# A change to a kernel

A Trainium2 kernel in raw Bass. Each change is traced through the code before it is run; then its result is given, and at the end why.

## The inputs

From the reference program:

~~~python
D_MODEL = 1024
BATCH = 1
SEQ = 128
DEPTH = 2
DEC_BATCH = 1
DEC_SEQ = 256
PAST_LEN = 128
GRID_W = 64
ROPE_BASE = 10000.0
NORM_EPS = 1e-6
N_MIXERS = 2
N_ATTN_LAYERS = (DEPTH + 1) // 2
N_RET_LAYERS = DEPTH // 2
DA_HEADS = 8
DA_HEAD_DIM = 64
DA_V_DIM = 2 * DA_HEAD_DIM
DA_QK_WIDTH = DA_HEADS * 2 * DA_HEAD_DIM
DA_QBLOCK = 128
RET_HEADS = 4
RET_DK = D_MODEL // RET_HEADS
RET_DV = 2 * RET_DK
RET_CHUNK = 128
N_EXPERTS = 16
N_GROUPS = 4
EXPERTS_PER_GROUP = N_EXPERTS // N_GROUPS
TOP_K = 2
D_EXPERT = D_MODEL // 2
kernel_name = 'hybrid_diffattn_retention_groupmoe_denoise_step'
F32 = jnp.float32
~~~

The reference program's inputs, by name, type and shape:

~~~text
x_prompt: float32 [1, 128, 1024]
x_sample: float32 [1, 256, 1024]
cache_attn_k: float32 [1, 1, 128, 8, 2, 64]
cache_attn_v: float32 [1, 1, 128, 8, 128]
state_ret_fwd: float32 [1, 1, 4, 256, 512]
state_ret_bwd: float32 [1, 1, 4, 256, 512]
c: float32 [1, 1024]
c_ctx: float32 [1024]
w_ada: float32 [2, 1024, 6144]
b_ada: float32 [2, 6144]
norm_mix_g: float32 [2, 1024]
norm_ffn_g: float32 [2, 1024]
final_norm_g: float32 [1024]
da_w_qkv: float32 [1, 1024, 3072]
da_lambda_q1: float32 [1, 64]
da_lambda_k1: float32 [1, 64]
da_lambda_q2: float32 [1, 64]
da_lambda_k2: float32 [1, 64]
da_subln_g: float32 [1, 128]
da_w_o: float32 [1, 1024, 1024]
ret_w_qkv: float32 [1, 1024, 4096]
ret_w_gate_fwd: float32 [1, 1024, 2048]
ret_w_gate_bwd: float32 [1, 1024, 2048]
ret_decay_fwd: float32 [1, 4]
ret_decay_bwd: float32 [1, 4]
ret_w_o: float32 [1, 2048, 1024]
w_router: float32 [1024, 16]
router_bias: float32 [16]
moe_w_gate: float32 [2, 16, 1024, 512]
moe_w_up: float32 [2, 16, 1024, 512]
moe_w_down: float32 [2, 16, 512, 1024]
~~~

## The kernel

This version passes the check below. Parts that the changes do not touch are left out, as marked.

~~~python
import math
from contextlib import ExitStack
import numpy as np
import concourse.bass as bass
from concourse import mybir
P = 128
D = 1024
KT = D // P
NP_TOK, NS_TOK = 128, 256
TOK = NP_TOK + NS_TOK
TT = TOK // P
SEG = ((0, 0, NP_TOK), (1, NP_TOK, TOK))
# ... lines 13 to 17 left out
NE, NG, EPG = 16, 4, 4
BLK = 64
MAXOV = 2 * TOK // BLK
GROUPS = (0, 3, 1, 2)
OVB = BLK // 2
OVMAX = 2 * TOK // OVB
LAST = NE - EPG
def side_plan():
    pair = lambda e, i: [("comb", e, i, 4), ("comb", e, i + 4, 7)]
    turn = lambda i: [("turn", None, i, 2), ("turn", None, i + 1, 3)]
    plan = {(e, 2 * i + 1): pair(e - 1, i) for e in range(LAST + 1, NE) for i in range(4)}
# ... lines 29 to 35 left out
        for kind, e, kt, place in plan[at]:
# ... lines 37 to 42 left out
NB = 8
LAM_INIT = 0.8 - 0.6 * math.exp(-0.3 * 0)
BIG = 1e30
def shape_constants():
    def angles(width):
        nf = width // 4
        row = np.repeat(np.arange(NS_TOK // 64), 64).astype(np.float32)
        col = np.tile(np.arange(64), NS_TOK // 64).astype(np.float32)
        freqs = np.power(np.float32(10000.0), -np.arange(nf, dtype=np.float32) / np.float32(nf)).astype(np.float32)
        return np.concatenate([row[:, None] * freqs, col[:, None] * freqs], axis=-1).astype(np.float32).T
    part = np.arange(P)
    base = {
        "ident": np.eye(P, dtype=np.float32),
        "before": (part[:, None] < part[None, :]).astype(np.float32),
        "iota": np.broadcast_to(np.arange(1, BLK + OVB + 1, dtype=np.float32), (P, BLK + OVB)),
# ... lines 58 to 63 stand in the diff
    sign = np.where(part % 64 < 32, -1.0, 1.0).astype(np.float32)[:, None]
    att = {
        "swap": (part[:, None] == (part[None, :] ^ 32)).astype(np.float32),
        "cos": np.cos(a).astype(np.float32),
        "sin": (np.sin(a) * sign).astype(np.float32),
    }
    b = angles(RDK)
    ret = {"cos": np.cos(b).astype(np.float32), "sin": np.sin(b).astype(np.float32)}
    j, u = part[:, None].astype(np.float32), np.arange(NS_TOK, dtype=np.float32)[None, :]
    dist = {
        "rel_f": np.concatenate([np.maximum(u - j, 0), P - 1 - j], 1),
        "keep_f": np.concatenate([(u >= j) * 1.0, np.ones((P, 1))], 1),
        "rel_b": np.concatenate([np.maximum(P + j - u, 0), j], 1),
        "keep_b": np.concatenate([(u <= P + j) * 1.0, np.ones((P, 1))], 1),
        "q_f": np.broadcast_to(u + 1, (P, NS_TOK)),
        "q_b": np.broadcast_to(NS_TOK - u, (P, NS_TOK)),
    }
    return base, att, ret, dist
def pack(tables):
# ... lines 83 to 86 left out
    return np.ascontiguousarray(np.concatenate([np.asarray(t, np.float32) for t in tables.values()], 1)), places
# ... lines 88 to 91 left out
def plan_jobs():
# ... lines 93 to 98 left out
    def out_proj(kind, layer):
        rows = [(("shrow", layer, i), "act") for i in range(4)]
# ... lines 101 to 127 left out
    last = HEADS - 1
# ... lines 129 to 150 left out
def plan_units():
# ... lines 152 to 169 left out
                 (("rg", h, 1), ("rg", h, 1, TT - 1)), (("state", h), ("ro", h, TT - 1, 1))]
    rest += [(("rwo", n), ("rwo", 2 * n + 1)) for n in range(4)]
# ... lines 172 to 178 stand in the diff
    y_prompt, y_sample, new_k, new_v, new_sf, new_sb = outs
    base, att, ret, dist = shape_constants()
    base_np, base_at = pack(base)
# ... lines 182 to 187 left out
    dist_d = nc.inline_tensor(dist_np.astype(mybir.dt.np(BF)), name="distance_tables").ap()
# ... lines 189 to 203 left out
    with ctx:
        def sb(name, shape, dt=F):
            return ctx.enter_context(nc.sbuf_tensor(name, shape, dt))
        def sem(name):
            return ctx.enter_context(nc.semaphore(name))
# ... lines 209 to 212 left out
        base_sb = sb("base_sb", [P, base_np.shape[1]])
# ... lines 214 to 218 left out
        ada_rows = sb("ada_rows", [P, 2, 512])
# ... lines 220 to 233 left out
        rows0, rows1 = sq_row[:, 0:P], sq_row[0:25, P:2 * P]
# ... lines 235 to 245 left out
        def table(tile, at, name):
            return tile[:, at[name][0]:at[name][1]]
        ident = table(base_sb, base_at, "ident")
        before = table(base_sb, base_at, "before")
        iota = table(base_sb, base_at, "iota")
# ... lines 251 to 303 left out
            return by_kt(wr_["g"]) if layer else hT
        def roT(f):
            return sq[:, f, :] if f < KT else hT[:, f - KT, :]
# ... lines 307 to 319 stand in the diff
        selw = wm["selw"].rearrange("p (t n s) -> p t n s", t=TT, n=2)
        oselw = wm["late"][:, 0:TOK].rearrange("p (t n s) -> p t n s", t=TT, n=4)
        wT, wTo = wm["wT"], wm["late"][:, TOK:2 * TOK]
# ... lines 323 to 330 left out
        yg = [wm["yg"].rearrange("p (t d) -> p t d", t=TT), hT[:, :, :].rearrange("p k t -> p (k t)").rearrange("p (t d) -> p t d", t=TT)]
        wt_all = wm["wt"].rearrange("p (c t) -> p c t", c=2)
        shrow = wm["yg"][:, 0:2 * D].rearrange("p (c h f) -> p c h f", c=2, h=2)
        gdiag = wm["dg"].rearrange("p (k f) -> p k f", k=KT)
        spare = [(sq, wm["yg"][:, 2 * D:3 * D]), (hT, wm["yg"][:, 0:D])]
        ytok = sq[:, :, :].rearrange("p k t -> p (k t)").rearrange("p (t d) -> p t d", t=TT)
        def yo(i):
            return wm["htok"][:, 512 * i:512 * i + 512]
# ... lines 339 to 343 left out
        psum = ctx.enter_context(nc.psum_tensor("psum", [P, NB, 512], F))
# ... lines 345 to 368 left out
        M = []
        for l in range(DEPTH):
            M.append({n: sem(f"moe{l}_{n}") for n in (
                "chosen", "routed", "scores", "idx", "sel", "gathered", "xs", "gu", "silu", "gated",
# ... lines 373 to 378 stand in the diff
        def emptied(eng, name):
            who, n = evac_no[name]
            eng.wait_ge(evac[who], n)
# ... lines 382 to 385 left out
        def settle(eng, l):
            eng.sem_inc(M[l]["passed"], 1)
        def bank(name):
            return psum[:, job_no[name] % NB, :]
# ... lines 390 to 395 left out
        def y_rows(i):
            half, t = i // TT, i % TT
            return (y_prompt[0] if t == 0 else y_sample[0, P * (t - 1):P * t])[:, 512 * half:512 * half + 512]
        block = ctx.enter_context(nc.Block())
        @block.sync
        def _(sp):
            sp.dma_start(base_sb[:, :], base_d).then_inc(in_tab, 16)
            sp.dma_start(xtok[:, 0, :], ins["x_prompt"][0]).then_inc(in_x, 16)
            sp.dma_start(xtok[:, 1:TT, :], ins["x_sample"][0].rearrange("(t p) d -> p t d", p=P)).then_inc(in_x, 16)
# ... lines 405 to 432 left out
            def load(name):
                if prior_of[name] is not None:
# ... lines 435 to 437 left out
                    else:
                        _, l, r = prior
                        e, part = moe_unit(r)
                        sp.wait_ge(M[l]["down" if part == 2 else "T"], e + 1)
# ... lines 442 to 444 left out
            for name, _, _ in UNITS:
                if name[0] != "moe":
# ... lines 447 to 449 left out
                    if name == ("ada",) + ADA_UNITS[0]:
                        sp.dma_start(cktok, ins["cache_attn_k"][0, 0].rearrange("t h c d -> t (h c d)")).then_inc(in_ck, 16)
                        sp.dma_start(cvt, ins["cache_attn_v"][0, 0].rearrange("t h d -> t (h d)")).then_inc(in_ck, 16)
                    if name == ("rv", 0):
                        sp.wait_ge(M[0]["down"], NE)
# ... lines 455 to 465 left out
                def expert_load(r):
                    e, part = moe_unit(r)
                    to = slot(("moe", l, r)).rearrange("p (k n) -> p k n", k=4 if part == 2 else KT)
                    sp.dma_start(to, weights(e, part)).then_inc(slot_full[slot_of[("moe", l, r)]], 16)
# ... lines 470 to 483 left out
                for r in range(6, 3 * NE - 2):
                    e, part = moe_unit(r - 6)
                    sp.wait_ge(m["down" if part == 2 else "T"], e + 1)
# ... lines 487 to 492 left out
        def _(pe):
# ... lines 494 to 503 left out
            mm, tr = nc.tensor.matmul, nc.tensor.transpose
# ... lines 505 to 575 left out
            def shift_rows(l):
                for i in range(4):
                    b = open_job(("shrow", l, i))
                    c, half = i // 2, i % 2
# ... lines 580 to 584 left out
                pe.wait_ge(in_wr, 16 * 2 * NG)
# ... lines 586 to 737 left out
            def experts(l):
                m = M[l]
                finish_logits(l)
                stat(2 * l + 1)
                for i in range(2 * TT):
                    b = open_job(("htok", l, i))
                    half, t = i // TT, i % TT
                    for j in range(4):
                        last = tr(b[:, P * j:P * j + P], scaled(l)[:, 4 * half + j, P * t:P * t + P], ident)
# ... lines 747 to 749 left out
                Mt = v3("M", TT + 1)
                mm(b[:, 0:NE * (TT + 1)], before, wm["M"], start=True, stop=False)
                for t in range(TT):
                    last = mm(b[:, NE * (t + 1):NE * (TT + 1)], ones[:, :], Mt[:, t:t + 1, :].broadcast_to([P, TT - t, NE]),
                              start=False, stop=t == TT - 1)
                done(last)
                for i in range(2 * TT):
                    emptied(pe, ("htok", l, i))
                def gather(half, kts):
# ... lines 759 to 766 stand in the diff
                    if k in (6, 7):
                        pe.wait_ge(spare_full[k - 6], 32 * (l + 1))
# ... lines 769 to 773 left out
                    width = D if part == 2 else 512
                    return [slot(name)[:, width * i:width * i + width] for i in range(SLOT // width)]
                def overflow(e, wg, wu):
                    lo = pe.value_load(RT[l][0:1, e:e + 1], min_val=0, max_val=OVMAX)
                    hi = pe.value_load(RT[l][0:1, e + 1:e + 2], min_val=0, max_val=OVMAX)
                    ov = psum[:, 7, :]
                    with pe.If(lo < hi):
# ... lines 781 to 788 left out
                        with pe.Fori(lo, hi) as o:
                            pe.wait_ge(m["o_sel"], o + e + 1)
                            for t in range(TT):
                                for j in range(4):
                                    last = mm(ov[OVB * j:OVB * j + OVB, 0:QC], osel[:, t, :], htok[:, t, QC * j:QC * j + QC],
                                              start=t == 0, stop=t == TT - 1)
                            last.then_inc(m["o_gathered"], 1)
                            if e >= LAST:
                                for t in range(TT):
                                    last = tr(psum[:, 4, P * t:P * t + P], oselw[:, t].rearrange("p n s -> p (n s)"), ident)
# ... lines 799 to 823 left out
                            if e >= LAST:
                                pe.wait_ge(m["o_y"], o + 1)
                                pe.wait_ge(m["o_wT"], o + 1)
                                for k in range(2):
                                    for j in range(4):
                                        rows = slice(OVB * j, OVB * j + OVB)
                                        last = mm(psum[:, OBANK[j], 0:TOK], oy[rows, P * k:P * k + P], wTo[rows, :], start=True, stop=True)
# ... lines 831 to 834 left out
                def combine(e, kt, out):
                    rows = slice(BLK * (kt // 4), BLK * (kt // 4) + BLK)
                    return mm(out, ysb[rows, e % 2, P * (kt % 4):P * (kt % 4) + P], wT[rows, :], start=True, stop=True)
                def side_work(at):
                    for kind, e, kt, place, n, before_, _ in side.get(at, ()):
                        if before_:
                            pe.wait_ge(m["side_added"], before_)
                        if kind == "comb":
                            pe.wait_ge(m["y"], e + 3)
                            pe.wait_ge(m["wT"], e - LAST + 1)
                            last = combine(e, kt, psum[:, place, 0:TOK])
                        else:
                            pe.wait_ge(m["xs"], NE)
                            pe.wait_ge(m["ytok"], TT)
                            for t in range(TT):
# ... lines 850 to 858 stand in the diff
                        q = it * 2 + par
                        for x in range(2):
                            e = q * 2 + x
                            wg, wu = unit(e, 0), unit(e, 1)
                            for kt in range(KT):
                                if x == 0 and kt % 4 == 0:
                                    pe.wait_ge(m["xs"], q * 2 + kt // 4 + 1)
                                xk = xs[:, par, kt, BLK * x:BLK * x + BLK]
                                mm(psum[0:BLK, x, :], xk, wg[kt], start=kt == 0, stop=kt == KT - 1)
                                last = mm(psum[BLK:P, x, :], xk, wu[kt], start=kt == 0, stop=kt == KT - 1)
                                if kt == KT - 1:
                                    last.then_inc(m["gu"], 1)
# ... lines 871 to 880 stand in the diff
                                last = tr(psum[:, x, BLK * k:BLK * k + BLK], ea[0:BLK, x, P * k:P * k + P],
                                          ident[0:BLK, 0:BLK])
                            last.then_inc(m["T"], 1)
                            if e >= LAST:
                                pe.wait_ge(m["selw"], e - LAST + 1)
                                if e > LAST:
                                    pe.wait_ge(m["side_added"], side[(e, 7)][-1][4] + 1)
                                for t in range(TT):
                                    last = tr(psum[:, 4, P * t:P * t + P], selw[:, t].rearrange("p n s -> p (n s)"), ident)
# ... lines 890 to 896 stand in the diff
                            for k in range(4):
                                mm(psum[0:BLK, 5 + x, :], eaT[:, x, k, :], wd[k][:, 0:512], start=k == 0, stop=k == 3)
                                last = mm(psum[BLK:P, 5 + x, :], eaT[:, x, k, :], wd[k][:, 512:D], start=k == 0, stop=k == 3)
# ... lines 900 to 908 left out
            for h in range(RH):
# ... lines 910 to 915 left out
                def turn_o(hh):
                    for t in range(TT):
                        pe.wait_ge(ro_ready, TT * hh + t + 1)
                        b = open_job(("roT", hh, t))
                        for f in range(4):
                            last = tr(b[:, P * f:P * f + P], ro[:, t, P * f:P * f + P], ident)
# ... lines 922 to 987 left out
            def turn_out(i, kts):
                b = early(("yout", i))
                half, t = i // TT, i % TT
# ... lines 991 to 1012 left out
        def _(act):
# ... lines 1014 to 1019 left out
            act.dma_start(rows0[0:96, :], ins["b_ada"].rearrange("l (n p) -> (l n) p", p=P)).then_inc(in_small, 16)
            act.dma_start(rows0[96:112, :], ins["norm_mix_g"].rearrange("l (n p) -> (l n) p", p=P)).then_inc(in_small, 16)
            act.dma_start(rows0[112:128, :], ins["norm_ffn_g"].rearrange("l (n p) -> (l n) p", p=P)).then_inc(in_small, 16)
            act.dma_start(rows1[0:8, :], ins["final_norm_g"].rearrange("(n p) -> n p", p=P)).then_inc(in_small, 16)
            act.dma_start(rows1[8:16, :], ins["c_ctx"].rearrange("(n p) -> n p", p=P)).then_inc(in_small, 16)
            act.dma_start(rows1[16:24, :], ins["c"][0].rearrange("(n p) -> n p", p=P)).then_inc(in_small, 16)
            act.dma_start(rows1[24:25, :], ins["da_subln_g"]).then_inc(in_small, 16)
            emptied(act, ("small", 1))
            act.wait_ge(pool_init, 2)
            A(cond[:, :, 0:1], cols1[:, 8:16].unsqueeze(2), ACT.Silu).then_inc(cond_ready, 1)
            A(cond[:, :, 1:2], cols1[:, 16:24].unsqueeze(2), ACT.Silu).then_inc(cond_ready, 1)
            def ada(units):
                for l, u in units:
                    filled(act, ("ada", l, u))
                    A(ada_rows[:, ada_at[(l, u)], :], bank(("ada", l, u)), ACT.Copy).then_inc(evac["act"], 1)
            def norm(n, first=0):
# ... lines 1036 to 1041 left out
                A(rmst[:, :], bank(("stat", n))[:, 48:48 + TT], ACT.Sqrt, bias=eps[:, :], scale=1.0 / D).then_inc(rms_root, 1)
# ... lines 1043 to 1149 left out
            def experts(l):
                m = M[l]
# ... lines 1152 to 1159 left out
                    A(squares(2 * l + 1)[:, kt, :], xT[:, kt, :], ACT.Square).then_inc(sq_ready, 1)
                shift_rows(l)
# ... lines 1162 to 1167 stand in the diff
                def take_xs(pair, par, half):
                    act.wait_ge(m["gathered"], pair * 2 + half + 1)
                    A(xs[:, par, 4 * half:4 * half + 4, :].rearrange("p k s -> p (k s)"), psum[:, 2 + half, :], ACT.Copy).then_inc(m["xs"], 1)
                def overflow(e):
                    lo = act.value_load(RT[l][0:1, e:e + 1], min_val=0, max_val=OVMAX)
                    hi = act.value_load(RT[l][0:1, e + 1:e + 2], min_val=0, max_val=OVMAX)
                    with act.If(lo < hi):
                        with act.Fori(lo, hi) as o:
                            act.wait_ge(m["o_gu"], o + 1)
                            A(osg[BLK:P, :], psum[0:BLK, 7, 0:QC], ACT.Silu).then_inc(m["o_silu"], 1)
                            if e >= LAST:
                                act.wait_ge(m["o_selT"], o + 1)
                                A(wTo, psum[:, 4, 0:TOK], ACT.Copy).then_inc(m["o_wT"], 1)
                            else:
                                act.sem_inc(m["o_wT"], 1)
                                act.wait_ge(m["o_y"], o + 1)
                                for j in range(4):
                                    act.dma_start(scratch[ds(o * OVB + LAST * BLK, OVB), QC * j:QC * j + QC],
# ... lines 1186 to 1188 left out
                act.wait_ge(m["routed"], 1)
                for it in range(NE // 4):
                    for par in range(2):
                        q = it * 2 + par
                        for x in range(2):
                            e = q * 2 + x
                            act.wait_ge(m["gu"], e + 1)
                            A(sg[BLK:P, x, :], psum[0:BLK, x, :], ACT.Silu).then_inc(m["silu"], 1)
                            overflow(e)
                            act.wait_ge(m["T"], e + 1)
                            A(eaT[:, x].rearrange("p k s -> p (k s)"), psum[:, x, 0:256], ACT.Copy).then_inc(m["aT"], 1)
                            if e >= LAST:
                                act.wait_ge(m["selT"], e - LAST + 1)
                                A(wT, psum[:, 4, 0:TOK], ACT.Copy).then_inc(m["wT"], 1)
                            if q + 1 < NE // 2:
                                take_xs(q + 1, 1 - par, x)
                            if e < LAST:
                                act.wait_ge(m["y"], e + 3)
                                for s in range(2):
                                    act.dma_start(scratch[e * BLK:e * BLK + BLK, 512 * s:512 * s + 512],
                                                  ysb[BLK * s:BLK * s + BLK, x, :]).then_inc(m[f"stored{x}"], 16)
                            if e == LAST + 1:
                                act.wait_ge(m["picked"], 32 * TT)
                                for t in range(TT):
                                    A(ytok[:, t, :], yg[0][:, t, :], ACT.Copy, scale=wt_all[:, 0, t:t + 1]).then_inc(m["half"], 1)
# ... lines 1214 to 1274 left out
        def _(dve):
# ... lines 1276 to 1289 left out
            def ada(units):
                for l, u in units:
                    filled(dve, ("adaT", l, u))
                    src = bank(("adaT", l, u)).rearrange("p (f j r) -> p f r j", f=4, j=4)[:, :, 0:2, :]
                    part = mod[:, l, 4 * u:4 * u + 4, :]
                    V.tensor_reduce(out=part, in_=src, axis=AX.X, op=ALU.add).then_inc(evac["dve"], 1)
                    emptied(dve, ("adaT", l, u))
                    bias = cols0[:, 48 * l + 4 * u:48 * l + 4 * u + 4].unsqueeze(2).broadcast_to([P, 4, 2])
                    V.tensor_tensor(part, part, bias, ALU.add).then_inc(mod_ready, 1)
# ... lines 1299 to 1400 left out
            for s in range(HEADS):
# ... lines 1402 to 1412 left out
                if s == 0:
# ... lines 1414 to 1416 left out
                    V.tensor_reduce(out=lam_s[:, 0:2], in_=lam_p[:, :, :], axis=AX.X, op=ALU.add).then_inc(lam_sum, 1)
# ... lines 1418 to 1444 left out
            def experts(l):
# ... lines 1446 to 1460 left out
                def token_rows(half):
                    for t in range(TT):
                        i = TT * half + t
                        filled(dve, ("htok", l, i))
                        V.scalar_tensor_tensor(out=htok[:, t, 512 * half:512 * half + 512], in0=bank(("htok", l, i)), scalar=rin[:, t:t + 1],
                                               in1=shrow[:, min(t, 1), half, :], op0=ALU.mult, op1=ALU.add).then_inc(evac["dve"], 1)
                emptied(dve, ("shrow", l, 3))
                token_rows(0)
                dve.wait_ge(in_wr, 16 * 2 * NG)
# ... lines 1470 to 1473 left out
                pair = wm["pair"].rearrange("p (g n) -> p g n", n=6)
                V.tensor_tensor(pair[:, :, 0:3], g4[:, :, 0:3], g4[:, :, 1:4], ALU.add)
                V.tensor_tensor(pair[:, :, 3:5], g4[:, :, 0:2], g4[:, :, 2:4], ALU.add)
                link(V.tensor_tensor(pair[:, :, 5:6], g4[:, :, 0:1], g4[:, :, 3:4], ALU.add))
                link(V.tensor_reduce(out=wm["gs"], in_=pair, axis=AX.X, op=ALU.max))
                gs3, gw3 = v3("gs", TT), v3("gw", TT)
                def first_largest(out3, in3, mx, w3, wx, order, n):
                    link(V.tensor_reduce(out=mx, in_=in3, axis=AX.X, op=ALU.max))
                    link(V.tensor_tensor(w3, in3, mx.unsqueeze(2).broadcast_to([P, TT, n]), ALU.is_ge))
                    link(V.tensor_tensor(w3, w3, order.unsqueeze(1).broadcast_to([P, TT, n]), ALU.mult))
                    link(V.tensor_reduce(out=wx, in_=w3, axis=AX.X, op=ALU.max))
                    link(V.tensor_tensor(out3, w3, wx.unsqueeze(2).broadcast_to([P, TT, n]), ALU.is_equal))
                first_largest(v3("ing", TT), gs3, wm["gm"], gw3, wm["gx"], table(base_sb, base_at, "first4"), NG)
                link(V.tensor_scalar(wm["pen"], wm["ing"], BIG, -BIG, ALU.mult, ALU.add))
                bcast4 = lambda name: wm[name].unsqueeze(2).broadcast_to([P, TT * NG, EPG])
                link(V.tensor_tensor(g4, g4, bcast4("ing"), ALU.mult))
                link(V.tensor_tensor(g4, g4, bcast4("pen"), ALU.add))
                mm_ = wm["m"].rearrange("p (c t e) -> p c t e", c=2, t=TT)
                wt = v3("wt", 2)
                for c in range(2):
                    first_largest(mm_[:, c], selb, wm["mx"], v3("w", TT), wm["wx"], table(base_sb, base_at, "first16"), NE)
# ... lines 1495 to 1497 left out
                V.tensor_tensor(wm["M"][:, 0:TT * NE], wm["m"][:, 0:TT * NE], wm["m"][:, TT * NE:], ALU.add).then_inc(m["chosen"], 1)
                dve.wait_ge(m["chosen"], 1)
                token_rows(1)
                R3, M3, hi = v3("R", TT), v3("M", TT + 1)[:, 0:TT], v3("hi", TT)
                filled(dve, ("rank", l))
# ... lines 1503 to 1512 stand in the diff
                nov_i = wm["cum"][:, 1:NE + 1].bitcast(I32)
                link(V.tensor_scalar(nov_i, count, -float(OVB + 1), 0.0, ALU.add, ALU.max))
                link(V.tensor_scalar(nov_i, nov_i, OVB.bit_length() - 1, None, ALU.logical_shift_right))
                link(V.tensor_copy(wm["nov"], nov_i))
                V.memset(wm["cum"][:, 0:1], 0.0)
# ... lines 1518 to 1523 stand in the diff
                link(V.tensor_tensor(wm["den"], wt[:, 0], wt[:, 1], ALU.add))
                link(V.reciprocal(wm["den"], wm["den"]))
                link(V.tensor_tensor(wt, wt, wm["den"].unsqueeze(1).broadcast_to([P, 2, TT]), ALU.mult))
                row0 = table(base_sb, base_at, "row0")
                link(V.scalar_tensor_tensor(out=wm["dd"], in0=wm["cum"][:, 0:NE], scalar=float(OVB), in1=row0, op0=ALU.mult, op1=ALU.subtract))
                link(V.tensor_scalar(wm["dd"], wm["dd"], float((LAST - 1) * BLK), None, ALU.add))
                link(V.tensor_scalar(hi, rank, float(BLK), None, ALU.is_ge))
                link(V.tensor_tensor(hi, hi, wm["dd"].unsqueeze(1).broadcast_to([P, TT, NE]), ALU.mult))
                link(V.tensor_tensor(hi, hi, rank, ALU.add))
                link(V.tensor_tensor(hi, hi, row0.unsqueeze(1).broadcast_to([P, TT, NE]), ALU.add))
                row = v3("row", 2)
                for c in range(2):
                    link(V.tensor_tensor(v3("pick", TT), mm_[:, c], hi, ALU.mult))
                    link(V.tensor_reduce(out=row[:, c], in_=v3("pick", TT), axis=AX.X, op=ALU.add))
                link(V.tensor_scalar(wm["notl"], v3("ing", TT)[:, :, NG - 1], -1.0, 1.0, ALU.mult, ALU.add))
                link(V.tensor_tensor(row, row, wm["notl"].unsqueeze(1).broadcast_to([P, 2, TT]), ALU.mult))
                V.tensor_copy(wm["idx"].bitcast(I32), wm["row"]).then_inc(m["idx"], 1)
                G3, G23 = v3("G", TT), v3("G2", TT)
                for c, to in enumerate((G3, G23)):
                    last = V.tensor_tensor(to, mm_[:, c, :, LAST:NE], wt[:, c].unsqueeze(2).broadcast_to([P, TT, EPG]), ALU.mult)
                link(last)
                link(V.tensor_tensor(wm["G"], wm["G"], wm["G2"], ALU.add))
                link(V.tensor_tensor(wt, wt, wm["notl"].unsqueeze(1).broadcast_to([P, 2, TT]), ALU.mult))
                dve.sem_inc(m["y"], 2)
                def next_block(e):
                    made = V.scalar_tensor_tensor(out=osel, in0=R3[:, :, e:e + 1].broadcast_to([P, TT, OVB]), scalar=-float(OVB),
                                                  in1=iota[:, OVB:BLK].unsqueeze(1).broadcast_to([P, TT, OVB]),
                                                  op0=ALU.add, op1=ALU.is_equal)
                    if e >= LAST:
                        for t in range(TT):
                            made = V.tensor_scalar(oselw[:, t], iota[:, BLK:BLK + OVB].unsqueeze(1).broadcast_to([P, 4, OVB]), R3[:, t, e:e + 1],
                                                   G3[:, t, e - LAST:e - LAST + 1], ALU.is_equal, ALU.mult)
                    made.then_inc(m["o_sel"], 1)
                def weigh_slots(e):
# ... lines 1558 to 1560 left out
                    last.then_inc(m["selw"], 1)
# ... lines 1562 to 1566 left out
                def side_work(at):
                    for kind, e, kt, place, n, _, added in side.get(at, ()):
# ... lines 1569 to 1571 left out
                        add_rows(psum[:, place, :], kt).then_inc(m["side_added"], 1)
                def overflow(e, lo):
                    hi_ = dve.value_load(RT[l][0:1, e + 1:e + 2], min_val=0, max_val=OVMAX)
                    ov = psum[:, 7, :]
                    with dve.If(lo < hi_):
# ... lines 1577 to 1582 left out
                        with dve.Fori(lo, hi_) as o:
# ... lines 1584 to 1589 left out
                            V.tensor_tensor(oa[0:BLK, :], osg[BLK:P, :], ov[BLK:P, 0:QC], ALU.mult).then_inc(m["o_gated"], 1)
                            dve.wait_ge(m["o_T"], o + 1)
                            V.tensor_copy(wm["oaT"], ov[:, 0:2 * BLK]).then_inc(m["o_aT"], 1)
# ... lines 1593 to 1596 left out
                            if e >= LAST:
                                for k in range(2):
                                    dve.wait_ge(m["o_comb"], o * 2 + k + 1)
                                    for j in range(4):
                                        last = add_rows(psum[:, OBANK[j], :], 2 * j + k)
# ... lines 1602 to 1605 left out
                            V.tensor_scalar(R3[:, :, e:e + 1], R3[:, :, e:e + 1], -float(OVB), None, ALU.add).then_inc(m["o_ranks"], 1)
                            dve.wait_ge(m["o_ranks"], o + 1)
                            next_block(e)
# ... lines 1609 to 1617 stand in the diff
                            if e:
                                dve.wait_ge(m["o_sel"], lo + e)
                            next_block(e)
# ... lines 1621 to 1623 left out
                                dve.wait_ge(mod_ready, 24)
                            for kt in range(KT):
                                side_work((e, kt))
# ... lines 1627 to 1632 stand in the diff
                                dve.wait_ge(m[f"stored{x}"], q * 32 + 32)
                            V.tensor_copy(ysb[:, x, :], psum[:, 5 + x, :]).then_inc(m["y"], 1)
                            if e == LAST + 1:
                                for t in range(TT):
                                    dve.wait_ge(m["half"], t + 1)
                                    V.scalar_tensor_tensor(out=ytok[:, t, :], in0=yg[1][:, t, :], scalar=wt[:, 1, t:t + 1], in1=ytok[:, t, :],
# ... lines 1639 to 1647 left out
            rcos, rsin = table(ret_tab, ret_at, "cos"), table(ret_tab, ret_at, "sin")
            keep = [table(dist_tab, dist_at, f"keep_{s}") for s in "fb"]
            I = lambda ap: ap.bitcast(I32)
            for h in range(RH):
                for j, (kind, t_) in enumerate((("rq", rq), ("rk", rk))):
# ... lines 1653 to 1656 left out
                    c2 = rcos.unsqueeze(1).broadcast_to([P, 2, NS_TOK])
# ... lines 1658 to 1664 left out
                for d in range(2):
                    V.tensor_tensor(qd[:, d], rq[:, :, P:TOK], qe[:, d, :].unsqueeze(1).broadcast_to([P, 2, NS_TOK]), ALU.mult).then_inc(qd_ready, 1)
# ... lines 1667 to 1680 left out
                V.tensor_tensor(rA[:, 1, 0:2 * P].rearrange("p (a t) -> p a t", a=2), b[:, 0:2 * P].rearrange("p (a t) -> p a t", a=2),
                                rE[:, 1, P:NS_TOK].unsqueeze(1).broadcast_to([P, 2, P]), ALU.mult).then_inc(evac["dve"], 1)
# ... lines 1683 to 1723 left out
        def _(pool):
# ... lines 1725 to 1735 left out
            for n, name in enumerate(("da_lambda_q1", "da_lambda_k1", "da_lambda_q2", "da_lambda_k2")):
                pool.dma_start(lamrow[:, n, :], ins[name].broadcast_to([P, HD])).then_inc(in_bc, 16)
            pool.dma_start(dec[:, 0, 0:RH], ins["ret_decay_fwd"].broadcast_to([P, RH])).then_inc(in_bc, 16)
            pool.dma_start(dec[:, 0, RH:2 * RH], ins["ret_decay_bwd"].broadcast_to([P, RH])).then_inc(in_bc, 16)
            filled(pool, ("q", 2))
            for g in range(NG):
                here, there = slice(EPG * g, EPG * g + EPG), slice(EPG * GROUPS[g], EPG * GROUPS[g] + EPG)
                pool.dma_start(rbias[:, here], ins["router_bias"].unsqueeze(0)[:, there].broadcast_to([P, EPG])).then_inc(in_wr, 16)
                pool.dma_start(wr[:, :, here], ins["w_router"].rearrange("(k p) e -> p k e", p=P)[:, :, there]).then_inc(in_wr, 16)
            zeroed = scratch[LAST * BLK:, :].rearrange("r d -> (r d)").rearrange("(n p d) -> n p d", p=64, d=2 * TOK)
# ... lines 1746 to 1751 stand in the diff
                total = pool.value_load(RT[l][0:1, LAST:LAST + 1], min_val=0, max_val=OVMAX)
                pool.wait_ge(m["idx"], 1)
# ... lines 1754 to 1757 left out
                idx = wm["idx"].bitcast(mybir.dt.uint32).rearrange("p (c t) -> p c t", c=2)
                for t in range(TT):
                    for c in range(2):
                        pool.indirect_dma_start(out=yg[c][:, t, :], out_offset=None, in_=scratch,
# ... lines 1762 to 1776 stand in the diff
          "da_lambda_k2", "da_subln_g", "da_w_o", "ret_w_qkv", "ret_w_gate_fwd", "ret_w_gate_bwd", "ret_decay_fwd",
          "ret_decay_bwd", "ret_w_o", "w_router", "router_bias", "moe_w_gate", "moe_w_up", "moe_w_down"]
OUTPUTS = [("y_prompt", (1, NP_TOK, D)), ("y_sample", (1, NS_TOK, D)), ("new_attn_k", (1, 1, NP_TOK, HEADS, 2, HD)),
           ("new_attn_v", (1, 1, NP_TOK, HEADS, HV)), ("new_ret_fwd", (1, 1, RH, RDK, RDV)), ("new_ret_bwd", (1, 1, RH, RDK, RDV))]
def kernel(**inputs):
# ... lines 1782 to 1784 left out
    arrays, ins = {}, {}
    for name in INPUTS:
        a = np.ascontiguousarray(inputs[name])
        arrays[f"in_{name}"] = a
# ... lines 1789 to 1794 stand in the diff
~~~

## The check

Each version is built for the chip and then run in the instruction-level simulator with its race detector on. The run must end, and the outputs must be finite and agree with the reference within bounds. A version can fail by a data race, a semaphore race, a deadlock, NaN or inf, wrong values, a read of memory that it has not written, or a refusal by the build. The simulator fills memory that was never written with NaN and refuses most reads of bytes that still belong to an earlier tile. The race detector takes semaphore waits and drains, with what follows from them, as order. Queue order serves between TensorE's matmuls and transposes, except in the row-tile case below; on another engine it does not order a compute instruction's write after an earlier compute instruction's read, whatever the distance. It also counts as data races, when nothing orders them, two engines on one PSUM bank and 32-partition quadrant, reads included; two matmuls from different row tiles of one tiling mode into one bank and quadrant; and two Pool instructions in which different Q7 cores both read or both write the same 16 partitions, the cores being counted from each operand's start partition. A wait on an engine's compute instruction covers its earlier compute instructions. Most reads of SBUF or PSUM bytes last written under another tensor's name are refused, padding included.

## Change 1, to the kernel above

~~~diff
--- before.py
+++ after.py
@@ -58,6 +58,7 @@
         "fold": ((part[:, None] % 32) == np.arange(NE)[None, :]).astype(np.float32),
         "first4": np.broadcast_to(NG - np.array(GROUPS, np.float32), (P, NG)),
         "first16": np.broadcast_to(np.arange(NE, 0, -1, dtype=np.float32), (P, NE)),
+        "token": (P * np.arange(TT)[None, :] + part[:, None]).astype(np.float32),
         "row0": np.broadcast_to(np.arange(NE, dtype=np.float32) * BLK, (P, NE)),
     }
     a = angles(HD)[part % 32]
@@ -172,7 +173,7 @@
     rest += [(("moe", 1, n), None) for n in range(3 * NE - 2)]
     order = (2, 3, 0, 1, 4, 5)
     return units + [u + (order[i % NSLOT],) for i, u in enumerate(rest)]
-def trunk_kernel(nc, ins, outs, scratch):
+def trunk_kernel(nc, ins, outs, scratch, token_rows_d):
     F, I32, BF = mybir.dt.float32, mybir.dt.int32, mybir.dt.bfloat16
     ALU, ACT, AX = mybir.AluOpType, mybir.ActivationFunctionType, mybir.AxisListType
     ds = bass.ds
@@ -307,13 +308,15 @@
         wm = carve({"htok": TT * D, "xs": 2 * D, "sel": TT * P, "sg": 2 * 512, "aT": 2 * 256,
                     "y": 2 * 512, "osel": TT * OVB, "ox": KT * OVB, "osg": QC, "oa": QC, "oaT": 2 * BLK, "oy": QC,
                     "yg": TT * D, "selw": TT * P, "wT": TOK, "late": 2 * TOK, "G": TT * EPG, "G2": TT * EPG, "notl": TT, "dg": D, "s": TT * NE, "selb": TT * NE, "pair": TT * NG * 6, "gs": TT * NG,
-                    "gm": TT, "gw": TT * NG, "gx": TT, "ing": TT * NG, "pen": TT * NG, "mx": TT, "w": TT * NE,
+                    "gm": TT, "ids": NE // 2, "gw": TT * NG, "gx": TT, "ing": TT * NG, "pen": TT * NG, "mx": TT, "w": TT * NE,
                     "wx": TT, "m": 2 * TT * NE, "pick": TT * NE, "wt": 2 * TT, "M": (TT + 1) * NE, "rk": (TT + 1) * NE,
                     "nov": NE, "cum": NE + 1, "R": TT * NE, "hi": TT * NE, "dd": NE, "row": 2 * TT,
                     "idx": 2 * TT, "den": TT})
         htok = wm["htok"].rearrange("p (t d) -> p t d", t=TT)
         xs = wm["xs"].rearrange("p (n k s) -> p n k s", n=2, k=KT)
-        sel = wm["sel"].rearrange("p (t x s) -> p t x s", t=TT, x=2)
+        sel = [wm[n].rearrange("p (t x s) -> p t x s", t=TT, x=2) for n in ("sel", "selw")]
+        xrows = [wm["yg"][:, D:2 * D], ada_rows[:, :, :].rearrange("p n d -> p (n d)")]
+        ids = wm["ids"].bitcast(mybir.dt.uint32)
         sg = wm["sg"].rearrange("p (x f) -> p x f", x=2)
         ea = sg
         wm["lg"] = wm["late"][:, 0:TOK + 2]
@@ -373,6 +376,7 @@
                 "T", "aT", "down", "y", "stored0", "stored1",
                 "o_ranks", "o_sel", "o_gathered", "o_rows", "o_turned", "o_xs", "o_gu", "o_silu", "o_gated", "o_T", "o_aT", "o_down", "o_y",
                 "o_stored", "picked", "half", "ytok", "passed", "side", "side_added", "selw", "selT", "wT",
+                "kept", "ids", "listed", "rows",
                 "o_selT", "o_wT", "o_comb", "o_added")})
         def filled(eng, name):
             eng.wait_ge(ps_filled, job_no[name] + 1)
@@ -759,8 +763,21 @@
                     for kt in kts:
                         out = psum[:, 2 + half, P * (kt % 4):P * (kt % 4) + P]
                         for t in range(TT):
-                            last = mm(out, htok[:, t, P * kt:P * kt + P], sel[:, t].rearrange("p x s -> p (x s)"),
+                            last = mm(out, htok[:, t, P * kt:P * kt + P], sel[0][:, t].rearrange("p x s -> p (x s)"),
                                       start=t == 0, stop=t == TT - 1)
+                    return last
+                def list_tokens(q):
+                    pe.wait_ge(m["sel"], q + 1)
+                    if q > 1:
+                        pe.wait_ge(m["listed"], q - 1)
+                    for t in range(TT):
+                        last = mm(psum[:, 4, 0:1], sel[q % 2][:, t].rearrange("p x s -> p (x s)"),
+                                  table(base_sb, base_at, "token")[:, t:t + 1], start=t == 0, stop=t == TT - 1)
+                    last.then_inc(m["ids"], 1)
+                def turn_rows(q, half, kts):
+                    pe.wait_ge(m["rows"], 16 * q)
+                    for kt in kts:
+                        last = tr(psum[:, 2 + half, P * (kt % 4):P * (kt % 4) + P], xrows[q % 2][:, P * kt:P * kt + P], ident)
                     return last
                 def unit(e, part):
                     k = 3 * e + part
@@ -850,9 +867,10 @@
                                 last = tr(psum[:, place, P * t:P * t + P], ytok[:, t, P * kt:P * kt + P], ident)
                         last.then_inc(m["side"], 1)
                 pe.wait_ge(m["sel"], 1)
-                for half in range(2):
-                    gather(half, range(4 * half, 4 * half + 4)).then_inc(m["gathered"], 1)
+                gather(0, range(4)).then_inc(m["gathered"], 1)
                 emptied(pe, ("rank", l))
+                list_tokens(1)
+                gather(1, range(4, KT)).then_inc(m["gathered"], 1)
                 pe.wait_ge(m["routed"], 1)
                 for it in range(NE // 4):
                     for par in range(2):
@@ -871,10 +889,11 @@
                                 side_work((e, kt))
                             overflow(e, wg, wu)
                             more = q + 1 < NE // 2
+                            if x == 0 and q + 2 < NE // 2:
+                                list_tokens(q + 2)
                             if more:
-                                pe.wait_ge(m["sel"], q + 2)
                                 pe.wait_ge(m["xs"], q * 2 + x + 1)
-                                gather(x, range(4 * x, 4 * x + 3))
+                                turn_rows(q + 1, x, range(4 * x, 4 * x + 3))
                             pe.wait_ge(m["gated"], e + 1)
                             settle(pe, l)
                             for k in range(4):
@@ -890,7 +909,7 @@
                                 last.then_inc(m["selT"], 1)
                             side_work((e, "T"))
                             if more:
-                                gather(x, (4 * x + 3,)).then_inc(m["gathered"], 1)
+                                turn_rows(q + 1, x, (4 * x + 3,)).then_inc(m["gathered"], 1)
                             wd = unit(e, 2)
                             pe.wait_ge(m["aT"], e + 1)
                             pe.wait_ge(m["y"], e + 1)
@@ -1162,6 +1181,10 @@
                 norm(2 * l + 1, 2)
                 emptied(act, ("stat", 2 * l + 1))
                 A(wm["s"], wm["selb"], ACT.Sigmoid).then_inc(m["scores"], 1)
+                for half in range(2):
+                    emptied(act, ("htok", l, TT * half + TT - 1))
+                    act.dma_start(token_rows_d.rearrange("(t p) d -> p t d", p=P)[:, :, 512 * half:512 * half + 512],
+                                  htok[:, :, 512 * half:512 * half + 512]).then_inc(m["kept"], 16)
                 act.sem_inc(m["stored0"], 32)
                 act.sem_inc(m["stored1"], 32)
                 act.sem_inc(m["o_stored"], 64)
@@ -1503,10 +1526,14 @@
                 link(V.scalar_tensor_tensor(out=wm["R"], in0=bank(("rank", l))[:, 0:TT * NE], scalar=1.0, in1=wm["M"][:, 0:TT * NE],
                                             op0=ALU.add, op1=ALU.mult))
                 def select(pair):
-                    V.tensor_tensor(sel, iota[:, 0:BLK].unsqueeze(1).unsqueeze(1).broadcast_to([P, TT, 2, BLK]),
+                    V.tensor_tensor(sel[pair % 2], iota[:, 0:BLK].unsqueeze(1).unsqueeze(1).broadcast_to([P, TT, 2, BLK]),
                                     R3[:, :, pair * 2:pair * 2 + 2].unsqueeze(3).broadcast_to([P, TT, 2, BLK]),
                                     ALU.is_equal).then_inc(m["sel"], 1)
+                def token_list(q):
+                    dve.wait_ge(m["ids"], q)
+                    V.tensor_copy(ids[:, q:q + 1], psum[:, 4, 0:1]).then_inc(m["listed"], 1)
                 select(0)
+                select(1)
                 V.tensor_copy(wm["rk"], bank(("rank", l))[:, 0:(TT + 1) * NE]).then_inc(evac["dve"], 1)
                 emptied(dve, ("rank", l))
                 rank, count = v3("rk", TT + 1)[:, 0:TT], wm["rk"][:, TT * NE:]
@@ -1518,6 +1545,7 @@
                 link(V.tensor_tensor_scan(wm["cum"][:, 1:NE + 1], ones[:, 0:NE], wm["nov"], 0.0, ALU.mult, ALU.add))
                 V.tensor_copy(RT[l][0:1, :], wm["cum"][0:1, :]).then_inc(m["routed"], 1)
                 dve.wait_ge(m["routed"], 1)
+                token_list(1)
                 for c in range(2):
                     link(V.tensor_tensor(v3("pick", TT), mm_[:, c], s3, ALU.mult))
                     link(V.tensor_reduce(out=wt[:, c], in_=v3("pick", TT), axis=AX.X, op=ALU.add))
@@ -1609,9 +1637,12 @@
                 for it in range(NE // 4):
                     for par in range(2):
                         q = it * 2 + par
-                        if q + 1 < NE // 2:
-                            dve.wait_ge(m["gathered"], q * 2 + 2)
-                            select(q + 1)
+                        if q + 2 < NE // 2:
+                            if q:
+                                dve.wait_ge(m["ids"], q)
+                            else:
+                                dve.wait_ge(m["gathered"], 2)
+                            select(q + 2)
                         for x in range(2):
                             e = q * 2 + x
                             lo = dve.value_load(RT[l][0:1, e:e + 1], min_val=0, max_val=OVMAX)
@@ -1627,6 +1658,8 @@
                             dve.wait_ge(m["silu"], e + 1)
                             V.tensor_tensor(ea[0:BLK, x, :], sg[BLK:P, x, :], psum[BLK:P, x, :], ALU.mult).then_inc(m["gated"], 1)
                             overflow(e, lo)
+                            if x == 0 and q + 2 < NE // 2:
+                                token_list(q + 2)
                             side_work((e, "T"))
                             dve.wait_ge(m["down"], e + 1)
                             if e < LAST + 2:
@@ -1746,6 +1779,15 @@
             filled(pool, ("v", 1, 0))
             for n in range(16):
                 pool.dma_start(zeroed[n], zrows).then_inc(zero_stored, 16)
+            def row_loads(l, pairs):
+                m = M[l]
+                pool.wait_ge(m["kept"], 32)
+                for q in pairs:
+                    pool.wait_ge(m["listed"], q)
+                    if q > 2:
+                        pool.wait_ge(m["gathered"], 2 * (q - 2) + 2)
+                    pool.indirect_dma_start(out=xrows[q % 2], out_offset=None, in_=token_rows_d,
+                                            in_offset=bass.IndirectOffsetOnAxis(ap=ids[:, q:q + 1], axis=0)).then_inc(m["rows"], 16)
             def pick_rows(l):
                 m = M[l]
                 pool.wait_ge(m["routed"], 1)
@@ -1762,15 +1804,17 @@
                                                 in_offset=bass.IndirectOffsetOnAxis(ap=idx[:, c, t:t + 1], axis=0)).then_inc(m["picked"], 16)
             pool.sem_inc(M[0]["o_down"], 1)
             pool.sem_inc(M[1]["o_down"], 1)
+            row_loads(0, range(1, NE // 2))
             pick_rows(0)
             for h in range(RH):
                 for t in range(TT):
                     emptied(pool, ("ro", h, t, 0))
                     G.tensor_tensor(rn[:, 0, :], rn[:, 0, :], rg[:, 0, t, :], ALU.mult).then_inc(gate_pool, 1)
             pool.wait_ge(stored_s, 16 * 4 * RH)
-            pool.wait_ge(M[1]["routed"], 1)
+            row_loads(1, (1,))
             for kt in range(KT):
                 G.tensor_scalar(gdiag[:, kt, :], ident, cols1[:, kt:kt + 1], None, ALU.mult).then_inc(gdiag_ready, 1)
+            row_loads(1, range(2, NE // 2))
             pick_rows(1)
 INPUTS = ["x_prompt", "x_sample", "cache_attn_k", "cache_attn_v", "state_ret_fwd", "state_ret_bwd", "c", "c_ctx", "w_ada",
           "b_ada", "norm_mix_g", "norm_ffn_g", "final_norm_g", "da_w_qkv", "da_lambda_q1", "da_lambda_k1", "da_lambda_q2",
@@ -1789,6 +1833,7 @@
         ins[name] = nc.dram_tensor(f"in_{name}", a.shape, mybir.dt.from_np(a.dtype), kind="ExternalInput").ap()
     outs = [nc.dram_tensor(f"out_{name}", shape, mybir.dt.float32, kind="ExternalOutput").ap() for name, shape in OUTPUTS]
     scratch = nc.dram_tensor("expert_rows", ((LAST + MAXOV) * BLK, D), mybir.dt.float32, kind="Internal").ap()
-    trunk_kernel(nc, ins, outs, scratch)
+    token_rows_d = nc.dram_tensor("token_rows", (TOK, D), mybir.dt.float32, kind="Internal").ap()
+    trunk_kernel(nc, ins, outs, scratch, token_rows_d)
     r = run_bass_kernel_spmd(nc, [arrays], core_ids=[0])
     return tuple(r.results[0][f"out_{name}"] for name, _ in OUTPUTS)
~~~

### Trace

1. The hunks in order.
- A `token` table, [P, 3], value 128t+p, is packed in `base_sb` (12 bytes per partition).
- `trunk_kernel` takes the DRAM argument `token_rows_d`.
- The carve gains `ids` (8 words). `sel` becomes a pair over `sel` and `selw`. `xrows` is `yg[D:2D]` and `ada_rows`.
- Semaphores `kept`, `ids`, `listed`, `rows` are added per layer.
- PE: `gather` reads `sel[0]`; `list_tokens` (bank 4, column 0) and `turn_rows` (banks 2, 3) are new.
- PE start: gather(0), rank emptied, list 1, gather(1). In the loop `list_tokens(q + 2)` is added, and `turn_rows(q+1)` replaces the gather and its `sel` wait.
- ACT: two DMAs store `htok` halves, `kept` += 16 each.
- DVE: `select` alternates buffers, two selects come up front, `token_list` is added, and the loop selects q+2.
- Pool: `row_loads` issues indirect loads, `rows` += 16 each; the `routed` wait before `gdiag` is replaced.
- The host side declares `token_rows` (384, 1024).

2. Values and shapes. `list_tokens(q)` multiplies sel^T [128 tokens, 128 slots] by a [128, 1] token column over three t, so PSUM partition 64x+s holds the token number. The largest is 383, and each slot has at most one match. An empty slot gives 0, so token 0's row is loaded instead of zeros. Does that leak? For e < 12 the junk rows of `scratch` are not the ones named by `idx`; for e >= 12, `combine` multiplies them by `wT`, whose entry is 0 for an empty slot. The junk is finite. `turn_rows` puts features on partitions and slots on the free axis, the layout of the old gather. Values hold.

3. The two select buffers. select(0) and select(1) give `sel` 2. Trip q=0 selects 2 into `sel[0]` after `gathered` >= 2, when both gathers of pair 0 have read it. Trip q=1 selects 3 into `sel[1]` after `ids` >= 1, which list_tokens(1) raised. Trip q=5 selects 7 after `ids` >= 5. Weighted selections use `selw` from e=12; DVE's token_list(7) at q=5 has already waited for `ids` >= 7, so PE's last read of it is covered.

4. Bank 4. list_tokens(1) follows `emptied(pe, ("rank", l))`. list_tokens(2) waits `listed` >= 1 and list_tokens(7) waits `listed` >= 6, so DVE has read the column before each rewrite. The first shown transpose into bank 4 is at e=12 behind `selw` >= 1, which DVE raises after token_list(7). The contents of `OBANK` are left out; nothing printed puts an overflow below e=12 in bank 4.

5. Could the starts wait on each other? DVE does select(0), select(1), the rank copy, then token_list(1) on `ids` >= 1. PE needs `sel` >= 2 and the rank copy, both already issued by DVE. ACT waits for the htok evacuations, which need its `scores` at most, issued before those waits. In trip q=0, PE list 2 needs `sel` >= 3, selected at DVE's trip start; DVE token_list(2) then needs `ids` >= 2. PE turn_rows(1) needs Pool's load 1, gated by `kept` >= 32 and `listed` >= 1. At q=6 PE needs load 7, gated by `listed` >= 7 (from q=5) and `gathered` >= 12 (end of q=4). No cycle.

6. DRAM and offsets. The only `kept` wait is for 32, the sum of both stores, so no partial count can pass it. Loads read `ids[:, q]` after `listed` >= q, and the PSUM-to-uint32 copy is a VectorE read of PSUM into SBUF, which is legal. Indices lie in 0..383.

7. Is `yg[D:2D]` free for load 2? `shrow` covers `yg[0:2D]`, but DVE's last `shrow` read is in `token_rows(1)`, before the copy that raises `listed` to 2. The spare weights take 0:D and 2D:3D, so they miss it. `pick_rows` writes D:2D later; its waits are partly left out (lines 1754 to 1757), so the order after pair 6's turn rests on them. Expert 11's stores do follow `y`, then `down` 12, which PE raises after turning pair 6. `ada_rows` is read by earlier PE jobs as far as printed.

8. Slot reuse by the loads. Load 3 overwrites `ada_rows` after `gathered` >= 4, when pair 1 is turned; load 7 waits 12. For `gdiag`, `listed` >= 1 is raised after DVE has waited for `routed`, so the removed wait is subsumed.

9. What does `rows` count? Every load of a layer adds 16 to one semaphore, and PE waits `rows` >= 16·q for pair q. Can load 2 be in flight while load 1's wait is open? Load 2 waits only `kept` >= 32 and `listed` >= 2; `if q > 2` skips the `gathered` wait. `listed` reaches 2 after DVE's token_list(2), which needs PE's list_tokens(2). PE issues that before `turn_rows(1, ...)`, hence before its first `pe.wait_ge(m["rows"], 16)`. DVE's other needs there, `gu` and `silu` of expert 0, do not involve load 1. So nothing orders load 1's completion before load 2's issue.

10. Does the shared Pool queue close that? The Trainium skill, "DMA: Bandwidth & Descriptors", says the 16 engines finish independently and nothing orders DMAs across them; with two DMAs in flight on one semaphore, increments of the later one can fill the earlier one's count. Fifteen engines at +1 and one at +2 would already pass 16 with one share of load 1 missing. Load 1's destination is `ada_rows`, so the transpose could read stale columns or rows.

11. Does it recur? Load 3 waits `gathered` >= 4, implying `rows` >= 16 was seen, not that load 2 landed. PE's next wait is for 32 with load 3 possibly issued: `listed` 3 comes from trip q=1 before turn_rows(2). The overlap recurs through load 7. Other printed DMA counts avoid this: `kept`, `picked` and `in_wr` are waited at full totals, while `stored0`/`stored1` and `slot_full` are split by slot.

12. Weighing. Values, bank 4, select buffers and liveness hold on the printed lines. The fault is the single `rows` semaphore: a wait for 16 that load 1 or load 2 can meet. In time, load 1 would normally land during expert 0's matmuls, so numbers would likely be right; an order-based detector should still object, first at layer 0's wait for 16. The stale xrows read is the same fault's data side. The remaining doubt is whether the detector treats loads on one Pool queue as finishing in order. The forecast is a semaphore race.

Verdict before the run: it fails with a semaphore race (chance of passing: 30 in 100).

### Result

The version failed with a semaphore race.

~~~text
SemaphoreRace: Pool (I-15757) increments semaphore 198:moe0_rows from 16 to 32 and is not ordered after PE (I-1902)'s wait for it >= 16, which can be met by Pool (I-15753) (incremented it to 16) and also by this update: on hardware the wait may pass after either.
~~~

## Trying a fix

Step 9 found this fault: I-15753 and I-15757 are Pool's loads 1 and 2 of layer 0, and I-1902 is PE's wait for 16. Each load must follow its predecessor's landing; a Pool wait supplies that for every pair without spending another semaphore per layer.

~~~diff
--- before.py
+++ after.py
@@ -1784,4 +1784,6 @@
                 pool.wait_ge(m["kept"], 32)
                 for q in pairs:
+                    if q > 1:
+                        pool.wait_ge(m["rows"], 16 * (q - 1))
                     pool.wait_ge(m["listed"], q)
                     if q > 2:
~~~

Before load q is issued, only q - 1 loads can have raised `rows`, so Pool's wait is exact. Load q's increments then follow all those that PE's wait for 16·(q - 1) counts, in both layers. No cycle arises, since an issued load needs nothing further, and no total changes. A data race over `ada_rows`, `yg` or bank 4, resting on left-out lines, could still have been hidden; a pass is more likely than not. Chance of passing: 70 in 100.

The patched version passed the check.

The run confirms the forecast; the patched version was not run on a chip. The patch cures the fault with more order than needed: it gives up the overlap of consecutive row loads. "Each load must follow its predecessor's landing" holds for a single semaphore on which PE waits for 16·q at pair q; with one semaphore per `xrows` slot the `gathered` wait would suffice. Both layers share `row_loads`, so no other place shown needs the mend.

## Why change 1 failed

The message reports the fault, and the DMA page of the Trainium skill states the hazard of two DMAs in flight on one semaphore. The rule is that a wait for a count must not be reachable through increments of a DMA ordered neither after that wait nor after the increments it counts. The second of these orders is the one that the patch supplies. Before the change these lines had no DMA to count: PE gathered from `htok` behind the `sel` wait.

A chip can be harmed too: the 16 engines finish independently, so PE could transpose `ada_rows` before load 1 has wholly landed. How often that would happen is not run.

The trace in hindsight. The forecast before the first run was right, by the right cause. Step 9 decided it, with step 10 supplying the rule. One false count, in step 10: "Fifteen engines at +1 and one at +2 would already pass 16 with one share of load 1 missing". That totals 17 over all sixteen engines, with no share missing. Fourteen at +1, one at +2 and one at 0 give 16 with one share missing. The conclusion stands. The result settles step 12's doubt for this wait: the detector does not take the increments of these two loads, though on one Pool queue, as landing in order. Steps 4 and 7 rested partly on left-out lines (`OBANK`, the waits in `pick_rows`); the patched version passed with both untouched. Step 4 also names the wrong transpose as the first into bank 4: at e = 12 `overflow` comes earlier and, where it runs, transposes `oselw` into that bank behind `o_sel`, not `selw`. That count needs `next_block(12)`, which DVE issues after `token_list(7)`, so the order that step 4 concludes still stands. The recurrence in step 11 recounts correctly, and the one wait in `row_loads` removes it as well.

To carry over. When a change adds a series of DMA loads, check whether the next load can be issued before the consumer's wait for the previous one; if it can, and nothing makes it wait until the previous load has landed, a cumulative count on one semaphore is unsafe, even with all loads on one queue.
